# A change to a kernel

A Trainium2 kernel in raw Bass. Each change is traced through the code before it is run; then its result is given, and at the end why.

## The inputs

From the reference program:

~~~python
D_MODEL = 1024
BATCH = 1
SEQ = 128
DEPTH = 2
DEC_BATCH = 1
DEC_SEQ = 128
PAST_LEN = 128
GRID_W = 64
ROPE_THETA = 10000.0
NORM_EPS = 1e-6
Q_BLOCK = 128
RET_HEADS = 4
RET_QK_DIM = 64
RET_V_DIM = 64
RET_CHUNK = 128
DIFF_HEADS = 4
DIFF_QK_DIM = 32
DIFF_V_DIM = 2 * DIFF_QK_DIM
MLA_HEADS = 8
MLA_Q_LORA = 256
MLA_KV_LORA = 128
MLA_NOPE_DIM = 64
MLA_ROPE_DIM = 32
MLA_V_DIM = 64
RET_QK_W = RET_HEADS * RET_QK_DIM
RET_V_W = RET_HEADS * RET_V_DIM
DIFF_QK_W = DIFF_HEADS * 2 * DIFF_QK_DIM
DIFF_V_W = DIFF_HEADS * DIFF_V_DIM
MLA_V_W = MLA_HEADS * MLA_V_DIM
MIX_W = RET_V_W + DIFF_V_W + MLA_V_W
IN_SPLITS = (RET_QK_W, RET_QK_W, RET_V_W, RET_V_W, DIFF_QK_W, DIFF_QK_W, DIFF_V_W, MLA_Q_LORA, MLA_KV_LORA, MLA_ROPE_DIM)
IN_W = sum(IN_SPLITS)
N_EXPERTS = 64
TOP_K = 6
N_GROUPS = 8
TOPK_GROUPS = 4
EXPERT_FF = 256
SHARED_FF = 256
ROUTED_SCALE = 2.5
EXPERT_BLOCK = 128
kernel_name = 'hybrid_ret_diff_mla_moe_dit_step'
~~~

The reference program's inputs, by name, type and shape:

~~~text
x_prompt: float32 [1, 128, 1024]
x_sample: float32 [1, 128, 1024]
cache_diff_k: float32 [1, 2, 4, 128, 64]
cache_diff_v: float32 [1, 2, 4, 128, 64]
cache_mla_ckv: float32 [1, 2, 128, 128]
cache_mla_kpe: float32 [1, 2, 128, 32]
state_ret_fwd: float32 [1, 2, 4, 64, 64]
state_ret_bwd: float32 [1, 2, 4, 64, 64]
c: float32 [1, 1024]
c_ctx: float32 [1024]
w_ada: float32 [2, 1024, 6144]
b_ada: float32 [2, 6144]
norm_mix: float32 [2, 1024]
norm_ffn: float32 [2, 1024]
norm_final: float32 [1024]
w_in: float32 [2, 1024, 2208]
ret_decay_fwd: float32 [2, 4]
ret_decay_bwd: float32 [2, 4]
diff_lambda: float32 [2, 4, 32]
diff_subln: float32 [2, 64]
mla_q_norm: float32 [2, 256]
mla_w_uq: float32 [2, 256, 768]
mla_kv_norm: float32 [2, 128]
mla_w_ukv: float32 [2, 128, 1024]
w_out: float32 [2, 1024, 1024]
router_w: float32 [2, 1024, 64]
router_bias: float32 [2, 64]
exp_w_gate: float32 [2, 64, 1024, 256]
exp_w_up: float32 [2, 64, 1024, 256]
exp_w_down: float32 [2, 64, 256, 1024]
sh_w_gate: float32 [2, 1024, 256]
sh_w_up: float32 [2, 1024, 256]
sh_w_down: float32 [2, 256, 1024]
~~~

## The kernel

This version passes the check below. Parts that the changes do not touch are left out, as marked.

~~~python
import math
from contextlib import ExitStack
import numpy as np
import concourse.bass as bass
from concourse import mybir
F32 = mybir.dt.float32
BF16 = mybir.dt.bfloat16
I32 = mybir.dt.int32
U32 = mybir.dt.uint32
ALU = mybir.AluOpType
ACT = mybir.ActivationFunctionType
AX = mybir.AxisListType
P = 128
D = 1024
NC_ = D // P
G = 2
T = G * P
DEPTH = 2
# ... lines 19 to 23 left out
MLA_H, MLA_N, MLA_R, MLA_V = 8, 64, 32, 64
# ... lines 25 to 27 left out
E = 64
GROUPS = 8
TOP_G, TOP_K = 4, 6
FF = 256
ROUTED_SCALE = 2.5
FIXED = 4
TURNS = 10
QUAD_CAP, PAIR_CAP = 32, 64
ROUNDS = 2 + 2 * TURNS
PER_TURN = 6
COLUMNS = E + PER_TURN
def quad_at(m):
    return FIXED + PER_TURN * m
def pair_at(m):
    return FIXED + PER_TURN * m + 4
# ... lines 43 to 49 stand in the diff
    a[:, 0] = np.eye(P)
    a[:, 1] = 1.0
# ... lines 52 to 70 left out
    a[:, 8] = np.maximum(i[None, :] - i[:, None], 0)
    a[:, 9] = np.maximum(i[:, None] - i[None, :], 0)
# ... lines 73 to 81 stand in the diff
        cap[quad_at(m):quad_at(m) + 4] = QUAD_CAP
        rank[pair_at(m):pair_at(m) + 2] = FIXED + 2 * m + np.arange(2)
        rank[quad_at(m):quad_at(m) + 4] = FIXED + 2 * TURNS + 4 * m + np.arange(4)
    a[:, 12, 16:16 + E] = cap
# ... lines 86 to 94 stand in the diff
        if l == 0:
            out += [("ada", n // 12, n % 12) for n in range(4)]
        if 2 * l in ADA_NORM:
            out.append(("ada", 1, ADA_NORM[2 * l] % 12))
        for k in range(5):
            out.append(("w_in", l, k))
# ... lines 101 to 108 left out
def trunk(nc, t, out):
    ctx = ExitStack()
    with ctx:
        def sb(name, shape, dt=F32):
            return ctx.enter_context(nc.sbuf_tensor(name, shape, dt))
        def sem(name):
            return ctx.enter_context(nc.semaphore(name))
        RING = 4
        gu = sb("gu", [P, RING, 2 * NC_ * FF])
        dn = sb("dn", [P, RING, 2, D])
# ... lines 119 to 124 left out
        b_ada = sb("b_ada", [P, DEPTH, 6, NC_])
        cond = sb("cond", [P, G, NC_])
        condw = sb("condw", [P, NC_, 32])
        mod = sb("mod", [P, DEPTH, 6, NC_, G])
        amp = sb("amp", [P, 2, NC_, G])
        rada = sb("rada", [P, 512])
# ... lines 131 to 151 left out
        def split(ap, *sizes):
            o, parts = 0, []
            for n in sizes:
                parts.append(ap[:, o:o + n])
                o += n
            return parts
# ... lines 158 to 192 left out
        xg = carve(NC_ * P).rearrange("p (c t) -> p c t", c=NC_)
# ... lines 194 to 222 left out
        fifth_gu = xh[:, :, :, :].rearrange("p a c t -> p (a c t)")
        fifth_dn = carve(2 * D).rearrange("p (j n) -> p j n", j=2)
        PS = ctx.enter_context(nc.psum_tensor("PS", [P, 8, 512], F32))
        def C(name, w=P, parts=P):
            return cst[0:parts, CO[name]:CO[name] + w]
        def col(name, w=1):
            o = CO["cols"] + COL[name]
            return cst[:, o:o + w]
# ... lines 231 to 243 left out
        def bc(ap, axis, n):
            u = ap.unsqueeze(axis)
            s = list(u.shape)
# ... lines 247 to 253 stand in the diff
            proj qk_ready rg_exp rv_ready dq_ready dk_ready cq_sq cqn_ready ckv_sq ckvn_ready
            decay_args decay_exps
# ... lines 256 to 262 left out
            zeroed sel_ready gated_ready gathered xg_a xg_b silu_ready hid_ready turned turn_out down_a parts_act parts_dve
            combined
# ... lines 265 to 273 stand in the diff
        starts = [0] + ends[:-1]
        item_slot, expert_slot = {}, []
        for l in range(DEPTH):
            off = 0 if l == 0 else expert_slot[l - 1][1]
# ... lines 278 to 305 stand in the diff
        def ada_here(step, l, k):
            for n in ADA_AT[l][k]:
                step(n)
        def projected(eng, l, k, part):
            if part == 0:
# ... lines 311 to 327 left out
        def chain(eng, own):
            count = [0]
            def link(ins):
                count[0] += 1
                ins.then_inc(own, 1)
                eng.wait_ge(own, count[0])
# ... lines 334 to 338 left out
        def over_flag(eng, l):
            eng.wait_ge(S["flag_ready"], l + 1)
# ... lines 341 to 346 stand in the diff
            o = ov[l]
            with sp.If(over_flag(sp, l) > 0):
                sp.wait_ge(S["up_done"], ROUNDS * (l + 1))
                sp.wait_ge(S["down_done"], ROUNDS * (l + 1))
                with sp.Fori(0, E) as e:
                    sp.wait_ge(o["comb"], e * OW + BEFORE)
                    x = expert_in(sp, l, bass.ds(e, 1))
                    for half, name in enumerate(("gate", "up")):
                        sp.dma_start(gu[:, 0, half * NC_ * FF:(half + 1) * NC_ * FF],
                                     t[f"exp_w_{name}"][l, bass.ds(x, 1)].rearrange("e (p c) n -> (e p) (c n)", c=NC_)
                                     ).then_inc(o["w"], 16)
                    sp.dma_start(dn[:, 0].rearrange("p j n -> p (j n)"),
                                 t["exp_w_down"][l, bass.ds(x, 1)].rearrange("e (p j) n -> (e p) (j n)", j=2)
                                 ).then_inc(o["w"], 16)
                sp.wait_ge(o["comb"], E * OW + BEFORE)
# ... lines 362 to 382 stand in the diff
                    sp.dma_start(dst, src).then_inc(S["small_in"], 16)
                    n_small[0] += 1
# ... lines 385 to 405 left out
            def load(dst, src, s):
                sp.dma_start(dst, src).then_inc(S[s], 16)
            for g, name in enumerate(("c_ctx", "c")):
                src = t[name] if name == "c_ctx" else t[name].rearrange("a d -> (a d)")
# ... lines 410 to 414 left out
            for l in range(DEPTH):
                for n in range(starts[l], ends[l]):
# ... lines 417 to 419 left out
                    if n - starts[l] >= RING:
                        sp.wait_ge(S["weights_used"], n - RING + 1)
                    elif l > 0:
                        sp.wait_ge(S["up_done"], ROUNDS * l - (1 if n - starts[l] < 3 else 0))
# ... lines 424 to 430 stand in the diff
                        src = t["w_in"][l].rearrange("(p c) n -> p c n", c=NC_)[:, :, 512 * it[2]:512 * it[2] + w]
                        dst = gu[:, slot, 0:NC_ * w].rearrange("p (c n) -> p c n", c=NC_)
                        sp.dma_start(dst, src).then_inc(gu_loaded[slot], 16)
                    elif it[0] == "w_out":
# ... lines 435 to 440 left out
                        src = t["w_out"][l, 512 * it[2]:512 * it[2] + 512].rearrange("(k p) n -> p k n", p=P)
                        dst = gu[:, slot, :].rearrange("p (k n) -> p k n", k=4)
                        sp.dma_start(dst, src).then_inc(gu_loaded[slot], 16)
                    elif it[0] == "mla":
                        sp.dma_start(gu[:, slot, 0:UQ].rearrange("p (k n) -> p k n", k=2),
                                     t["mla_w_uq"][l].rearrange("(k p) n -> p k n", p=P)).then_inc(gu_loaded[slot], 16)
                        sp.dma_start(gu[:, slot, UQ:UQ + UKV], t["mla_w_ukv"][l]).then_inc(gu_loaded[slot], 16)
                    else:
                        for half, name in enumerate(("gate", "up")):
                            sp.dma_start(gu[:, slot, half * NC_ * FF:(half + 1) * NC_ * FF],
                                         t[f"sh_w_{name}"][l].rearrange("(p c) n -> p (c n)", c=NC_)
                                         ).then_inc(gu_loaded[slot], 16)
                        if l > 0:
# ... lines 454 to 508 stand in the diff
            pool.memset(condw[:, :, :], 0.0)
            pool.memset(cr[:, :, :], 0.0).then_inc(S["zeroed"], 1)
            for name in ("hid_ready", "parts_dve"):
# ... lines 512 to 534 left out
        def _(act):
# ... lines 536 to 539 left out
            A(condw[:, :, 0:G], cond[:, :, :].rearrange("p g c -> p c g"), ACT.Silu).then_inc(S["cond_ready"], 1)
            settle("cond_ready")
            act.wait_ge(S["turned_x"], 1)
# ... lines 543 to 551 stand in the diff
                for b in range(4):
                    if k == 0:
# ... lines 554 to 558 left out
                A(small[:, 0:T], PS[:, 6, 0:T], ACT.Sqrt, bias=col("eps"), scale=1.0 / D).then_inc(S["std_ready"], 1)
# ... lines 560 to 566 left out
                for c in range(NC_):
                    act.wait_ge(S["xn_ready"], NC_ * k + c + 1)
                    A(hT[:, c, 0:P], xn[:, c, 0:P], ACT.Identity, scale=amp[:, w, c, 0:1],
                      bias=mod[:, l, 3 * w, c, 0:1]).then_inc(S["h_a"], 1)
# ... lines 571 to 581 left out
            for l in range(DEPTH):
# ... lines 583 to 699 left out
                for s in range(3):
                    for g in range(G):
                        if s == 0:
                            act.wait_ge(S["t_h"], 2 * l + g + 1)
                            src = PS[:, 2 * g:2 * g + 2, :].rearrange("p b (c t) -> p (b c) t", c=4)
                        else:
                            act.wait_ge(S["part_d"], 4 * l + 2 * (s - 1) + g + 1)
                            src = rem[:, g].rearrange("p (c t) -> p c t", c=NC_)
# ... lines 708 to 716 left out
                def gated_results(n):
                    half = slice(512 * n, 512 * n + 512)
                    A(yy[:, half], PS[:, 7 - n, :], ACT.Identity, scale=slot_gate[:, 0:1])
                    return A(ypart[0][:, half], PS[:, 7 - n, :], ACT.Identity, scale=slot_gate[:, 0:1])
                def second_part(n):
                    half = slice(512 * n, 512 * n + 512)
# ... lines 723 to 725 left out
                r0, g0 = ROUNDS * l, (ROUNDS + 1) * l
                act.wait_ge(S["gathered"], 2 * g0 + 1)
                A(xg[:, 0:4], PS[:, 4, :].rearrange("p (c t) -> p c t", c=4), ACT.Copy).then_inc(S["xg_a"], 1)
                def hidden_and_parts(m, u):
                    act.wait_ge(S["up_done"], m * 2 + (r0 + u + 1))
                    A(sact, PS[:, 5, 0:FF], ACT.Silu).then_inc(S["silu_ready"], 1)
                    act.wait_ge(S["gathered"], m * 4 + (2 * (g0 + u + 1) + 1))
                    A(xg[:, 0:4], PS[:, 4, :].rearrange("p (c t) -> p c t", c=4), ACT.Copy).then_inc(S["xg_a"], 1)
                    for n in range(2):
                        act.wait_ge(S["down_a" if n == 0 else "down_done"], m * 2 + (r0 + u + 1))
                        gated_results(n).then_inc(S["parts_act"], 1)
                    for n in range(2):
                        act.wait_ge(S["parts_dve"], m * 8 + (4 * (r0 + u) + n + 1 + BEFORE))
                        second_part(n).then_inc(S["parts_act"], 1)
                for u in range(2):
                    hidden_and_parts(0, u)
                with act.Fori(0, TURNS) as m:
                    for u in (2, 3):
                        hidden_and_parts(m, u)
                o = ov[l]
# ... lines 746 to 757 stand in the diff
                                second_part(n).then_inc(o["parts_act"], 1)
            for b in range(4):
                g, half = divmod(b, 2)
                act.wait_ge(S["turned_y"], b + 1)
                A(hT[:, 2 * b:2 * b + 2, :].rearrange("p c t -> p (c t)"), PS[:, 4 + b, :], ACT.Square,
                  accum_out=small[:, 2 * g + half:2 * g + half + 1]).then_inc(S["y_sq"], 1)
            act.wait_ge(S["y_ms"], 1)
            A(small[:, 6:8], small[:, 4:6], ACT.Sqrt, bias=col("eps"), scale=1.0 / D).then_inc(S["y_std"], 1)
# ... lines 766 to 771 left out
        def _(v):
# ... lines 773 to 775 left out
            v.tensor_copy(xT[:, :, P:T], PS[:, 2:4, :].rearrange("p b (c t) -> p (b c) t", c=4)).then_inc(S["xT_d"], 1)
# ... lines 777 to 797 stand in the diff
                    ALU.mult).then_inc(S["amp_ready"], 1)
                settle("amp_ready")
            def norm(k):
                v.wait_ge(S["std_ready"], k + 1)
# ... lines 802 to 805 left out
                def modulated(c):
                    v.wait_ge(S["xn_ready"], NC_ * k + c + 1)
                    ts(hT[:, c, P:T], xn[:, c, P:T], amp[:, w, c, 1:2], mod[:, l, 3 * w, c, 1:2], ALU.mult,
                       ALU.add).then_inc(S["h_d"], 1)
                if k == 0:
# ... lines 811 to 818 stand in the diff
                for c in range(NC_):
# ... lines 820 to 827 stand in the diff
                lam_r = r_lam(l).rearrange("p (a b d) -> p a b d", a=2, b=2)
                prod = small[:, 400:464].rearrange("p (a d) -> p a d", a=2)
                link(tt(prod, lam_r[:, :, 0], lam_r[:, :, 1], ALU.mult))
                v.tensor_reduce(small[:, 298:300], prod, AX.X, ALU.add).then_inc(S["decay_args"], 1)
# ... lines 832 to 836 left out
                for h in range(RET_H):
                    dst = dmat[:, h % 2, h // 2]
# ... lines 839 to 848 left out
            for l in range(DEPTH):
# ... lines 850 to 1046 left out
                for s in range(2):
                    for g in range(G):
                        v.wait_ge(S["part_a"], 6 * l + 2 * s + g + 1)
                        r = rem[:, g].rearrange("p (c t) -> p c t", c=NC_)
                        src = PS[:, 2 * g:2 * g + 2, :].rearrange("p b (c t) -> p (b c) t", c=4) if s == 0 else r
# ... lines 1052 to 1100 left out
                v.tensor_copy(order_i[0:1, l, :], PS[0:1, 4, 192:256]).then_inc(S["order_ready"], 1)
# ... lines 1102 to 1109 left out
                r0, g0, s0_ = ROUNDS * l, (ROUNDS + 1) * l, (ROUNDS + 2) * l
# ... lines 1111 to 1126 left out
                def remainder(n):
                    half = slice(512 * n, 512 * n + 512)
                    return tt(yy[:, half], yy[:, half], ypart[0][:, half], ALU.subtract)
                def third_part(n):
                    half = slice(512 * n, 512 * n + 512)
# ... lines 1132 to 1142 left out
                def hidden_and_parts(m, u, gate_next, choose_after):
                    b = u % 2
                    v.wait_ge(S["silu_ready"], m * 2 + (r0 + u + 1))
                    tt(hh, sact, PS[:, 5, FF:2 * FF], ALU.mult).then_inc(S["hid_ready"], 1)
                    v.wait_ge(S["turned"], m * 2 + (r0 + u + 1))
# ... lines 1148 to 1152 left out
                    v.tensor_copy(xg[:, 4:8], PS[:, 4, :].rearrange("p (c t) -> p c t", c=4)).then_inc(S["xg_b"], 1)
                    for n in range(2):
                        v.wait_ge(S["parts_act"], m * 8 + (4 * (r0 + u) + n + 1))
                        remainder(n).then_inc(S["parts_dve"], 1)
                    for n in range(2):
                        v.wait_ge(S["parts_act"], m * 8 + (4 * (r0 + u) + n + 3))
                        third_part(n).then_inc(S["parts_dve"], 1)
# ... lines 1160 to 1168 left out
                with v.If(over_flag(v, l) > 0):
                    with v.Fori(0, E) as e:
                        for w in range(OW):
                            v.wait_ge(o["comb"], e * OW + (w + BEFORE))
                            p_ap = pos.rearrange("p e g -> p (e g)")[:, bass.ds(e * 2, 2)]
                            w_ap = wgt.rearrange("p e g -> p (e g)")[:, bass.ds(e * 2, 2)]
                            cap = cst[:, bass.ds(e + (CO["cols"] + COL["cap"]), 1)]
                            ts(fl[:, 0:2], p_ap, cap, float(-P * w), ALU.subtract, ALU.add).then_inc(o["sel"], 1)
                            v.wait_ge(o["sel"], e * (3 * OW) + (3 * w + 1))
# ... lines 1178 to 1188 stand in the diff
                                remainder(n).then_inc(o["parts_dve"], 1)
                            for n in range(2):
                                v.wait_ge(o["parts_act"], e * (4 * OW) + (4 * w + n + 3))
                                third_part(n).then_inc(o["parts_dve"], 1)
# ... lines 1193 to 1202 left out
            tt(small[:, 4:6], small[:, 0:4:2], small[:, 1:4:2], ALU.add).then_inc(S["y_ms"], 1)
# ... lines 1204 to 1212 left out
        def _(pe):
            mmul = pe.matmul
            def turn(dst, src, parts=P):
# ... lines 1216 to 1223 left out
            def turn_caches():
# ... lines 1225 to 1230 left out
                for l in range(DEPTH):
                    turn(PS[:, 5, l * P:l * P + P], cl[:, l])
                for l in range(DEPTH):
                    ins = turn(PS[0:MLA_QK, 5, (2 + l) * P:(3 + l) * P], cr[:, l])
                ins.then_inc(S["turned_x"], 1)
            def piece(it):
# ... lines 1237 to 1267 stand in the diff
                        pe.wait_ge(S["sq_ready"], 4 * k + c // 2 + 1)
# ... lines 1269 to 1275 stand in the diff
                        pe.wait_ge(S["h_a"], NC_ * fresh + k + 1)
                        pe.wait_ge(S["h_d"], NC_ * fresh + k + 1)
                    ins = mmul(PS[0:lhs(k).shape[-1], bank, o:o + rhs(k).shape[-1]], lhs(k), rhs(k), start=(k == 0),
                               stop=(k == NC_ - 1))
                return ins
            for l in range(DEPTH):
                norm(2 * l)
                if l == 0:
                    pe.wait_ge(S["cond_ready"], 1)
                    pe.wait_ge(S["std_ready"], 1)
# ... lines 1286 to 1289 left out
                def wcol(w, a, n, width=512):
                    wv = w[:, 0:NC_ * width].rearrange("p (c n) -> p c n", c=NC_)
# ... lines 1292 to 1356 left out
                for g in range(G):
                    for m in range(2):
                        for b in range(2):
                            hp = slice(64 * b, 64 * b + 64)
# ... lines 1361 to 1364 left out
                for m in range(2):
                    for b in range(2):
                        hp = slice(64 * b, 64 * b + 64)
# ... lines 1368 to 1426 left out
                wv = w_ukv.rearrange("p (h n) -> p h n", h=MLA_H)[:, :, MLA_N:]
# ... lines 1428 to 1439 left out
                def scores(u):
# ... lines 1441 to 1445 left out
                    for c in range(2):
                        for r in range(4):
                            dst = PS[:, r, c * 256:c * 256 + nk * P]
# ... lines 1449 to 1525 left out
                pe.wait_ge(S["std_ready"], 2 * l + 2)
# ... lines 1527 to 1542 left out
                mmul(PS[0:2, 4, 192:256], cst[0:E, CO["cols"] + COL["i"]:CO["cols"] + COL["i"] + 2], chosen, start=True,
                     stop=True)
                pe.wait_ge(S["turned_masks"], l + 1)
# ... lines 1546 to 1552 stand in the diff
                def shared_down(quarter):
                    for c in (2 * quarter, 2 * quarter + 1):
                        for j in range(2):
                            ins = mmul(PS[:, c // 2, (c % 2) * T:(c % 2) * T + T], wd[:, j, c], shh[:, j],
# ... lines 1557 to 1559 left out
                pe.wait_ge(S["order_ready"], l + 1)
# ... lines 1561 to 1564 left out
                mmul(PS[:, 4, 2 * E:3 * E], C("ones"), mask[:, 1], start=False, stop=True).then_inc(S["rank_done"], 1)
                shared_down(1)
                r0, g0 = ROUNDS * l, (ROUNDS + 1) * l
                def gather(b, half):
                    for c in range(4 * half, 4 * half + 4):
                        for g in range(G):
                            for s in range(3):
                                ins = mmul(PS[:, 4, (c % 4) * P:(c % 4) * P + P], h3[:, g, s, c], onehot[b][:, g],
                                           start=(g == 0 and s == 0), stop=(g == 1 and s == 2))
                    return ins
                def scatter():
                    for c in range(NC_):
                        for y in ypart:
                            part = y.rearrange("p (t c) -> p c t", c=NC_)[:, c]
# ... lines 1579 to 1581 left out
                def turn_pair(b):
                    for j in range(2):
                        turn(PS[:, 6, j * P:j * P + P], hh.rearrange("p (t j) -> p j t", j=2)[:, j])
                    for g in range(G):
                        mmul(PS[:, 6, (2 + g) * P:(3 + g) * P], onehot[b][:, g], identb, start=True, stop=True)
                    for g in range(G):
                        ins = mmul(PS[:, 5, 0:2], gated[:, g], C("ones", 2), start=(g == 0), stop=(g == 1))
                    return ins
                pe.wait_ge(S["sel_ready"], (ROUNDS + 2) * l + 1)
                gather(0, 0).then_inc(S["gathered"], 1)
                shared_down(2)
# ... lines 1593 to 1612 stand in the diff
                    if u == 0:
                        pe.wait_ge(S["zeroed"], l + 2)
                    scatter()
                    pe.wait_ge(S["hid_ready"], m * 2 + (r0 + u + 1 + BEFORE))
                    pe.wait_ge(S["gated_ready"], m * 2 + (g0 + u + 1))
                    turn_pair(b).then_inc(S["turned"], 1)
# ... lines 1619 to 1647 stand in the diff
                pe.wait_ge(S["xg_b"], (ROUNDS + 1) * (l + 1))
                with pe.If(over_flag(pe, l) > 0):
                    with pe.Fori(0, E) as e:
# ... lines 1651 to 1675 stand in the diff
            for g in range(G):
                for c in range(NC_):
                    if g == 0 and c % 2 == 0:
                        pe.wait_ge(S["x_bank"], x_banks(2 * DEPTH - 1) + c // 2 + 1)
                    ins = turn(PS[:, 4 + 2 * g + c // 4, (c % 4) * P:(c % 4) * P + P], xT[:, c, g * P:g * P + P])
# ... lines 1681 to 1700 left out
~~~

## The check

Each version is built for the chip and then run in the instruction-level simulator with its race detector on. The run must end, and the outputs must be finite and agree with the reference within bounds. A version can fail by a data race, a semaphore race, a deadlock, NaN or inf, wrong values, a read of memory that it has not written, or a refusal by the build. The simulator fills memory that was never written with NaN and refuses most reads of bytes that still belong to an earlier tile.

## Change 1, to the kernel above

~~~diff
--- before.py
+++ after.py
@@ -43,7 +43,7 @@
 CONSTS = ["ident", "ones", "rot_d", "rot_m", "cos_d", "sin_d", "cos_m", "sin_m", "fwd", "bwd", "before", "iota", "cols",
           "order"]
 CO = {n: P * i for i, n in enumerate(CONSTS)}
-COL = {"i+1": 0, "C-i": 1, "C-1-i": 2, "i": 3, "eps": 4, "sel": 5, "first": 7, "cap": 16}
+COL = {"i+1": 0, "C-i": 1, "C-1-i": 2, "i": 3, "eps": 4, "sel": 5, "first": 13, "cap": 16}
 def shape_constants():
     a = np.zeros((P, len(CONSTS), P), np.float32)
     i = np.arange(P)
@@ -73,9 +73,11 @@
     a[:, 10] = i[:, None] < i[None, :]
     a[:, 11] = i[None, :]
     a[:, 12, 0], a[:, 12, 1], a[:, 12, 2], a[:, 12, 3], a[:, 12, 4] = i + 1, P - i, P - 1 - i, i, EPS
-    a[:, 12, 5], a[:, 12, 6] = i % 32 == 0, i % 32 == 1
+    for j in range(4):
+        for g in range(G):
+            a[32 * j + g, 12, 5 + (j // 2) * 4 + g * 2 + j % 2] = 1.0
     first = np.maximum(FIXED - i, 0) * 1e6 + (P - i)
-    a[:, 12, 7] = first
+    a[:, 12, 13] = first
     cap = np.full(E, PAIR_CAP)
     rank = np.arange(E)
     for m in range(TURNS):
@@ -86,9 +88,10 @@
     a[:, 13, 0:E], a[:, 13, E:2 * E] = first[:E], rank
     return a.reshape(P, len(CONSTS) * P)
 ADA_AT = [[[4], [5], [6], [7], [8], [9], [10, 11], [12], [13], [14, 15]],
-          [[], [], [], [], [18], [19], [20, 21], [22], [], [23]]]
-ADA_NORM = {1: 16, 2: 17}
-ADA_BY = [16, 24]
+          [[], [], [], [17], [18], [19], [20, 21], [22], [], [23]]]
+ADA_NORM = {2: 16}
+ADA_BY = [4, 6]
+THIRD = 2048
 def stream_items():
     out = []
     for l in range(DEPTH):
@@ -247,7 +250,8 @@
             s[axis] = n
             return u.to_broadcast(s)
         names = """const_in x_in mod_in small_in gain_in router_in router_done weights_used store_done
-            up_done down_done sh_down order_ready fifth_gu_in fifth_dn_in
+            gate_done up_done down_done sh_down order_ready sh_dn_in fixed_dn_in
+            quad_gate_in quad_up_in quad_dn_in pair_gate_in pair_up_in pair_dn_in
             cond_ready turned_x xT_a xT_d setup_evict_a setup_evict_d caches_placed
             ada_r ada_sel ada_mod
             sq_ready ss_ready std_ready xn_ready h_a h_d amp_ready
@@ -265,9 +269,8 @@
             turned_y y_sq y_ms y_std y_done act_own dve_own""".split()
         S = {n: sem(n) for n in names}
         gu_loaded = [sem(f"gu_loaded{j}") for j in range(RING)]
-        dn_loaded = [sem(f"dn_loaded{j}") for j in range(RING)]
         ov = [{n: sem(f"over{l}_{n}") for n in
-               "w sel gath xg up silu hid turn out down parts_act parts_dve comb".split()} for l in range(DEPTH)]
+               "w sel pe xg silu hid out parts_act parts_dve comb".split()} for l in range(DEPTH)]
         items = stream_items()
         number = {it: n for n, it in enumerate(items)}
         ends = [number[("shared", l, 0)] + 1 for l in range(DEPTH)]
@@ -278,28 +281,22 @@
             for n in range(starts[l], ends[l]):
                 item_slot[n] = (off + n - starts[l]) % RING
             expert_slot.append([(off + ends[l] - starts[l] + j) % RING for j in range(RING)])
-        loaded_at, cum, dcum = {}, [0] * RING, [0] * RING
-        gu_base, dn_base, shared_dn = [], [], []
+        loaded_at, cum, fixed_at = {}, [0] * RING, []
         for l in range(DEPTH):
             for n in range(starts[l], ends[l]):
                 cum[item_slot[n]] += 32 if items[n][0] in ("shared", "mla") else 16
                 loaded_at[items[n]] = cum[item_slot[n]]
-            dcum[RING - 1] += 16
-            shared_dn.append(dcum[RING - 1])
-            for j in range(RING):
+            for j in range(FIXED):
                 cum[expert_slot[l][j]] += 32
-                dcum[j] += 16
-            gu_base.append([cum[expert_slot[l][j]] for j in range(RING)])
-            dn_base.append(list(dcum))
-            for j in range(RING):
-                cum[expert_slot[l][j]] += 32 * TURNS * (2 if j == 0 else 1)
-                dcum[j] += 16 * TURNS * (2 if j == 0 else 1)
+            fixed_at.append([cum[expert_slot[l][j]] for j in range(FIXED)])
         UQ, UKV = 2 * MLA_H * MLA_QK, MLA_H * (MLA_N + MLA_V)
         def w_ada_view(it):
             _, l, q = it
-            return t["w_ada"][l].rearrange("(p c) n -> p c n", c=NC_)[:, :, q * 512:(q + 1) * 512]
+            third, quarter = divmod(q, 4)
+            return t["w_ada"][l].rearrange("(p c) n -> p c n", c=NC_)[:, 2 * quarter:2 * quarter + 2,
+                                                                      third * THIRD:(third + 1) * THIRD]
         items_ada = [("ada", n // 12, n % 12) for n in range(12 * DEPTH)]
-        ada_first = (0, 4, 16)
+        ada_flushed = (0, 4, 16)
         stores_in_layer = 6
         small_total = 16 * (4 + 4 * DEPTH + DEPTH * 7)
         mod_total = 16 * 3 * DEPTH
@@ -341,6 +338,7 @@
             return eng.value_load(flag_i[0:1, l:l + 1], min_val=0, max_val=1)
         BEFORE = 1
         OW = 2
+        GATHERED, UPPED, TURNED, DOWNED, PE_STEPS = 1, 3, 4, 5, 6
         def expert_in(sp, l, at):
             return sp.value_load(order_i[0:1, l, at], min_val=0, max_val=E - 1)
         def over_loads(sp, l):
@@ -362,21 +360,33 @@
         block = ctx.enter_context(nc.Block())
         @block.sync
         def _(sp):
-            def load_gu(j, l, x):
+            def gate_or_up(l, x, half):
+                return t[f"exp_w_{('gate', 'up')[half]}"][l, bass.ds(x, 1)].rearrange("e (p c) n -> (e p) (c n)", c=NC_)
+            def down(l, x):
+                return t["exp_w_down"][l, bass.ds(x, 1)].rearrange("e (p j) n -> (e p) (j n)", j=2)
+            def gu_block(j, l, half):
+                whole = gu[:, expert_slot[l][j], :] if j < RING else fifth_gu
+                return whole[:, half * NC_ * FF:(half + 1) * NC_ * FF]
+            def dn_block(j):
+                return (dn[:, j] if j < RING else fifth_dn).rearrange("p j n -> p (j n)")
+            def load_fixed(j, l):
                 slot = expert_slot[l][j]
-                for half, name in enumerate(("gate", "up")):
-                    src = t[f"exp_w_{name}"][l, bass.ds(x, 1)].rearrange("e (p c) n -> (e p) (c n)", c=NC_)
-                    dst = gu[:, slot, half * NC_ * FF:(half + 1) * NC_ * FF]
-                    sp.dma_start(dst, src).then_inc(gu_loaded[slot], 16)
-            def load_dn(j, l, x):
-                src = t["exp_w_down"][l, bass.ds(x, 1)].rearrange("e (p j) n -> (e p) (j n)", j=2)
-                sp.dma_start(dn[:, j].rearrange("p j n -> p (j n)"), src).then_inc(dn_loaded[j], 16)
-            def load_fifth_half(l, x, half):
-                src = t[f"exp_w_{('gate', 'up')[half]}"][l, bass.ds(x, 1)].rearrange("e (p c) n -> (e p) (c n)", c=NC_)
-                sp.dma_start(fifth_gu[:, half * NC_ * FF:(half + 1) * NC_ * FF], src).then_inc(S["fifth_gu_in"], 16)
-            def load_fifth_dn(l, x):
-                src = t["exp_w_down"][l, bass.ds(x, 1)].rearrange("e (p j) n -> (e p) (j n)", j=2)
-                sp.dma_start(fifth_dn.rearrange("p j n -> p (j n)"), src).then_inc(S["fifth_dn_in"], 16)
+                for half in range(2):
+                    sp.dma_start(gu_block(j, l, half), gate_or_up(l, j, half)).then_inc(gu_loaded[slot], 16)
+            def load_fixed_dn(j, l):
+                sp.dma_start(dn_block(j), down(l, j)).then_inc(S["fixed_dn_in"], 16)
+            def load_quad(j, l, x, part):
+                if part == 2:
+                    sp.dma_start(dn_block(j), down(l, x)).then_inc(S["quad_dn_in"], 16)
+                else:
+                    sp.dma_start(gu_block(j, l, part), gate_or_up(l, x, part)
+                                 ).then_inc(S["quad_up_in" if part else "quad_gate_in"], 16)
+            def load_pair(j, l, x, part):
+                if part == 2:
+                    sp.dma_start(dn_block(j), down(l, x)).then_inc(S["pair_dn_in"], 16)
+                else:
+                    sp.dma_start(gu_block(j, l, part), gate_or_up(l, x, part)
+                                 ).then_inc(S["pair_up_in" if part else "pair_gate_in"], 16)
             def small_loads():
                 n_small = [0]
                 def load(dst, src):
@@ -424,7 +434,7 @@
                     slot = item_slot[n]
                     if it[0] == "ada":
                         src = w_ada_view(it)
-                        dst = gu[:, slot, :].rearrange("p (c n) -> p c n", c=NC_)
+                        dst = gu[:, slot, :].rearrange("p (c n) -> p c n", c=2)
                         sp.dma_start(dst, src).then_inc(gu_loaded[slot], 16)
                     elif it[0] == "w_in":
                         w = min(512, IN_W - 512 * it[2])
@@ -454,55 +464,46 @@
                             sp.wait_ge(S["down_done"], ROUNDS * l)
                         sp.dma_start(dn[:, RING - 1].rearrange("p j n -> p (j n)"),
                                      t["sh_w_down"][l].rearrange("(p j) n -> p (j n)", j=2)
-                                     ).then_inc(dn_loaded[RING - 1], 16)
+                                     ).then_inc(S["sh_dn_in"], 16)
                 for j in range(FIXED):
                     sp.wait_ge(S["weights_used"], ends[l] - RING + j + 1)
-                    load_gu(j, l, j)
+                    load_fixed(j, l)
                     if j == 1:
-                        load_dn(0, l, 0)
-                        load_dn(1, l, 1)
+                        load_fixed_dn(0, l)
+                        load_fixed_dn(1, l)
                     if j == 2:
-                        load_dn(2, l, 2)
-                r0 = ROUNDS * l
+                        load_fixed_dn(2, l)
+                r0, used = ROUNDS * l, [S[n] for n in ("gate_done", "up_done", "down_done")]
                 sp.wait_ge(S["order_ready"], l + 1)
-                x = expert_in(sp, l, slice(pair_at(0), pair_at(0) + 1))
-                load_fifth_half(l, x, 0)
-                load_fifth_half(l, x, 1)
-                load_fifth_dn(l, x)
+                xf = expert_in(sp, l, slice(pair_at(0), pair_at(0) + 1))
+                for part in range(3):
+                    load_pair(RING, l, xf, part)
                 sp.wait_ge(S["sh_down"], l + 1)
-                load_dn(3, l, 3)
-                for h in range(2):
-                    xs = [expert_in(sp, l, slice(quad_at(0) + j, quad_at(0) + j + 1)) for j in (2 * h, 2 * h + 1)]
-                    sp.wait_ge(S["up_done"], r0 + h + 1)
-                    for j in range(2):
-                        load_gu(2 * h + j, l, xs[j])
-                    sp.wait_ge(S["down_done"], r0 + h + 1)
-                    for j in range(2):
-                        load_dn(2 * h + j, l, xs[j])
+                load_fixed_dn(3, l)
+                xs = [expert_in(sp, l, slice(quad_at(0) + j, quad_at(0) + j + 1)) for j in range(4)]
+                xp = expert_in(sp, l, slice(pair_at(0) + 1, pair_at(0) + 2))
+                for part in range(3):
+                    for j in range(4):
+                        if j % 2 == 0:
+                            sp.wait_ge(used[part], r0 + j // 2 + 1)
+                        load_quad(j, l, xs[j], part)
+                for part in range(3):
+                    sp.wait_ge(used[part], r0 + 3)
+                    load_pair(0, l, xp, part)
                 with sp.Fori(0, TURNS - 1) as m:
-                    xp = expert_in(sp, l, bass.ds(m * PER_TURN + (pair_at(0) + 1), 1))
                     xs = [expert_in(sp, l, bass.ds(m * PER_TURN + (quad_at(1) + j), 1)) for j in range(4)]
                     xf = expert_in(sp, l, bass.ds(m * PER_TURN + pair_at(1), 1))
-                    sp.wait_ge(S["up_done"], m * 2 + (r0 + 3))
-                    load_gu(0, l, xp)
-                    for j in range(1, 4):
-                        load_gu(j, l, xs[j])
-                    sp.wait_ge(S["down_done"], m * 2 + (r0 + 3))
-                    load_dn(0, l, xp)
-                    for j in range(1, 4):
-                        load_dn(j, l, xs[j])
-                    sp.wait_ge(S["up_done"], m * 2 + (r0 + 4))
-                    load_gu(0, l, xs[0])
-                    for half in range(2):
-                        load_fifth_half(l, xf, half)
-                    sp.wait_ge(S["down_done"], m * 2 + (r0 + 4))
-                    load_dn(0, l, xs[0])
-                    load_fifth_dn(l, xf)
-                xp = expert_in(sp, l, slice(E - 1, E))
-                sp.wait_ge(S["up_done"], r0 + ROUNDS - 1)
-                load_gu(0, l, xp)
-                sp.wait_ge(S["down_done"], r0 + ROUNDS - 1)
-                load_dn(0, l, xp)
+                    xp = expert_in(sp, l, bass.ds(m * PER_TURN + (pair_at(1) + 1), 1))
+                    for part in range(3):
+                        sp.wait_ge(used[part], m * 2 + (r0 + 3))
+                        for j in range(1, 4):
+                            load_quad(j, l, xs[j], part)
+                        sp.wait_ge(used[part], m * 2 + (r0 + 4))
+                        load_quad(0, l, xs[0], part)
+                    for part in range(3):
+                        load_pair(RING, l, xf, part)
+                        sp.wait_ge(used[part], m * 2 + (r0 + 5))
+                        load_pair(0, l, xp, part)
                 over_loads(sp, l)
         @block.gpsimd
         def _(pool):
@@ -543,9 +544,11 @@
             A(xT[:, :, 0:P], PS[:, 0:2, :].rearrange("p b (c t) -> p (b c) t", c=4), ACT.Copy).then_inc(S["xT_a"], 1)
             settle("xT_a")
             def ada(n):
+                if n % 4 < 3:
+                    return
                 act.wait_ge(S["weights_used"], number[items_ada[n]] + 1)
-                if n >= 1:
-                    act.wait_ge(S["ada_sel"], n)
+                if n > 3:
+                    act.wait_ge(S["ada_sel"], n // 4)
                 A(rada[:, :], PS[:, 7, :], ACT.Copy).then_inc(S["ada_r"], 1)
                 settle("ada_r")
             def norm(k):
@@ -746,12 +749,12 @@
                 with act.If(over_flag(act, l) > 0):
                     with act.Fori(0, E) as e:
                         for w in range(OW):
-                            act.wait_ge(o["gath"], e * (2 * OW) + (2 * w + 1))
+                            act.wait_ge(o["pe"], e * (PE_STEPS * OW) + (PE_STEPS * w + GATHERED))
                             A(xg[:, 0:4], PS[:, 4, :].rearrange("p (c t) -> p c t", c=4), ACT.Copy).then_inc(o["xg"], 1)
-                            act.wait_ge(o["up"], e * OW + (w + 1))
+                            act.wait_ge(o["pe"], e * (PE_STEPS * OW) + (PE_STEPS * w + UPPED))
                             A(sact, PS[:, 5, 0:FF], ACT.Silu).then_inc(o["silu"], 1)
                             for n in range(2):
-                                act.wait_ge(o["down"], e * (2 * OW) + (2 * w + n + 1))
+                                act.wait_ge(o["pe"], e * (PE_STEPS * OW) + (PE_STEPS * w + DOWNED + n))
                                 gated_results(n).then_inc(o["parts_act"], 1)
                             for n in range(2):
                                 act.wait_ge(o["parts_dve"], e * (4 * OW) + (4 * w + n + 1 + BEFORE))
@@ -777,21 +780,19 @@
             settle("xT_d")
             v.wait_ge(S["xT_a"], 1)
             v.wait_ge(S["const_in"], 48)
-            def ada(n):
-                la, q = divmod(n, 12)
-                half = q % 2
-                hp = slice(64 * half, 64 * half + 64)
-                v.wait_ge(S["ada_sel"], n + 1)
-                tt(mod[hp, la, q // 2], PS[hp, 6, 0:16].rearrange("p (c g) -> p c g", g=G),
-                   bc(b_ada[hp, la, q // 2], 2, G), ALU.add).then_inc(S["ada_mod"], 1)
+            def ada(third):
+                la, q = divmod(third, 3)
+                v.wait_ge(S["ada_sel"], third + 1)
+                tt(mod[:, la, 2 * q:2 * q + 2], PS[:, 6, 0:32].rearrange("p (c s g) -> p s c g", s=2, g=G),
+                   bc(b_ada[:, la, 2 * q:2 * q + 2], 3, G), ALU.add).then_inc(S["ada_mod"], 1)
                 settle("ada_mod")
             def ada_lag(l, k):
                 for n in ADA_AT[l][k]:
-                    if n not in ada_first:
-                        ada(n - 1)
+                    if n % 4 == 0 and n not in ada_flushed:
+                        ada(n // 4 - 1)
             def amplify(k):
                 l, w = divmod(k, 2)
-                v.wait_ge(S["ada_mod"], (4, 16, 16, 24)[k])
+                v.wait_ge(S["ada_mod"], (1, 4, 4, 6)[k])
                 if k >= 2:
                     v.wait_ge(S["h_a"], NC_ * (k - 1))
                 stt(amp[:, w], mod[:, l, 3 * w + 1], 1.0, bc(gains[:, 2 * w + l], 2, G), ALU.add,
@@ -811,8 +812,7 @@
                     for c in range(NC_):
                         normed(c)
                     v.wait_ge(S["mod_in"], mod_total)
-                    for n in range(4):
-                        ada(n)
+                    ada(0)
                     amplify(0)
                 else:
                     normed(0)
@@ -820,8 +820,6 @@
                     if k > 0 and c + 1 < NC_:
                         normed(c + 1)
                     modulated(c)
-                if k in ADA_NORM and ADA_NORM[k] not in ada_first:
-                    ada(ADA_NORM[k] - 1)
             def lam_init_of(l):
                 return 0.8 - 0.6 * math.exp(-0.3 * l)
             def prepare(l):
@@ -1178,11 +1176,11 @@
                             tt(onehot[0], bc(C("iota"), 1, G), bc(fl[:, 0:2], 2, P), ALU.is_equal).then_inc(o["sel"], 1)
                             v.wait_ge(o["sel"], e * (3 * OW) + (3 * w + 2))
                             tt(gated, onehot[0], bc(w_ap, 2, P), ALU.mult).then_inc(o["sel"], 1)
-                            v.wait_ge(o["gath"], e * (2 * OW) + (2 * w + 2))
+                            v.wait_ge(o["pe"], e * (PE_STEPS * OW) + (PE_STEPS * w + GATHERED + 1))
                             v.tensor_copy(xg[:, 4:8], PS[:, 4, :].rearrange("p (c t) -> p c t", c=4)).then_inc(o["xg"], 1)
                             v.wait_ge(o["silu"], e * OW + (w + 1))
                             tt(hh, sact, PS[:, 5, FF:2 * FF], ALU.mult).then_inc(o["hid"], 1)
-                            v.wait_ge(o["turn"], e * OW + (w + 1))
+                            v.wait_ge(o["pe"], e * (PE_STEPS * OW) + (PE_STEPS * w + TURNED))
                             turned_out().then_inc(o["out"], 1)
                             for n in range(2):
                                 v.wait_ge(o["parts_act"], e * (4 * OW) + (4 * w + n + 1))
@@ -1237,31 +1235,31 @@
                 n = number[it]
                 pe.wait_ge(gu_loaded[item_slot[n]], loaded_at[it])
                 return gu[:, item_slot[n], :]
-            def ada_select(n):
-                half = (n % 12) % 2
-                pe.wait_ge(S["ada_r"], n + 1)
-                if n >= 1:
-                    pe.wait_ge(S["ada_mod"], n)
+            def ada_select(third):
+                pe.wait_ge(S["ada_r"], third + 1)
+                if third > 0:
+                    pe.wait_ge(S["ada_mod"], third)
                 for c in range(NC_):
-                    ins = mmul(PS[64 * half:64 * half + 64, 6, 2 * c:2 * c + 2],
-                               rada[:, :].rearrange("p (t c) -> p c t", c=NC_)[:, c], col("sel", 2), start=True, stop=True)
+                    for half in range(2):
+                        ins = mmul(PS[64 * half:64 * half + 64, 6, 4 * c:4 * c + 4],
+                                   rada[:, :].rearrange("p (t c) -> p c t", c=NC_)[:, c], col("sel", 8)[:, half:8:2],
+                                   start=True, stop=True)
                 ins.then_inc(S["ada_sel"], 1)
-            def ada(n, flush=False, norm=None):
+            def ada(n, flush=False):
                 w = piece(items_ada[n])
-                if n >= 1:
-                    pe.wait_ge(S["ada_r"], n)
-                wv = w.rearrange("p (c n) -> p c n", c=NC_)
-                for kk in range(2):
+                third, quarter = divmod(n, 4)
+                if quarter == 0 and third > 0:
+                    pe.wait_ge(S["ada_r"], third)
+                wv = w.rearrange("p (c n) -> p c n", c=2)
+                for c in range(2):
                     for j in range(4):
-                        k = 2 * j + kk
-                        ins = mmul(PS[32 * j:32 * j + 32, 7, :], condw[:, k, :], wv[:, k], start=(kk == 0), stop=(kk == 1))
+                        ins = mmul(PS[32 * j:32 * j + 32, 7, :], condw[:, 2 * quarter + c, :], wv[:, c, 512 * j:512 * j + 512],
+                                   start=(quarter == 0 and c == 0), stop=(quarter == 3 and c == 1))
                 ins.then_inc(S["weights_used"], 1)
-                if n not in ada_first:
-                    if norm is not None:
-                        pe.wait_ge(S["std_ready"], norm + 1)
-                    ada_select(n - 1)
+                if quarter == 0 and n not in ada_flushed:
+                    ada_select(third - 1)
                 if flush:
-                    ada_select(n)
+                    ada_select(third)
             def norm(k):
                 for c in range(NC_):
                     if c % 2 == 0:
@@ -1269,7 +1267,7 @@
                     ins = mmul(PS[:, 6, 0:T], C("ones"), hT[:, c], start=(c == 0), stop=(c == NC_ - 1))
                 ins.then_inc(S["ss_ready"], 1)
                 if k in ADA_NORM:
-                    ada(ADA_NORM[k], norm=k)
+                    ada(ADA_NORM[k])
             def project(bank, o, lhs, rhs, fresh=None):
                 for k in range(NC_):
                     if fresh is not None:
@@ -1546,7 +1544,7 @@
                 for a in range(4):
                     ins = mmul(PS[:, 4, 256 + E * a:256 + E * a + E], turned_in[:, a], chosen, start=True, stop=True)
                 ins.then_inc(S["sorted"], 1)
-                pe.wait_ge(dn_loaded[RING - 1], shared_dn[l])
+                pe.wait_ge(S["sh_dn_in"], 16 * (l + 1))
                 pe.wait_ge(S["sh_h"], l + 1)
                 pe.wait_ge(S["part_a"], 6 * l + 6)
                 wd = dn[:, RING - 1].rearrange("p j (t c) -> p j c t", c=NC_)
@@ -1593,20 +1591,21 @@
                 shared_down(3).then_inc(S["sh_down"], 1)
                 pe.wait_ge(S["xg_a"], g0 + 1)
                 gather(0, 1).then_inc(S["gathered"], 1)
-                def ring_gu(j):
-                    return gu[:, expert_slot[l][j], :].rearrange("p (u k n) -> p k u n", u=2, k=NC_)
-                def expert_round(m, u, gus, dns):
+                def halves(whole):
+                    return whole.rearrange("p (u k n) -> p u k n", u=2, k=NC_)
+                def expert_round(m, u, gus, dns, gates_in, ups_in, downs_in):
                     b, w = u % 2, P // len(gus)
                     pe.wait_ge(S["xg_b"], m * 2 + (g0 + u + 1))
                     pe.wait_ge(S["xg_a"], m * 2 + (g0 + u + 1))
                     pe.wait_ge(S["hid_ready"], m * 2 + (r0 + u + BEFORE))
-                    for _, loaded, count in gus:
-                        pe.wait_ge(loaded, count)
-                    for k in range(NC_):
-                        for h, (weights, _, _) in enumerate(gus):
-                            ins = mmul(PS[w * h:w * h + w, 5, :], xg[:, k, w * h:w * h + w], weights[:, k],
-                                       start=(k == 0), stop=(k == NC_ - 1))
-                    ins.then_inc(S["up_done"], 1)
+                    for half, loads in enumerate((gates_in, ups_in)):
+                        for loaded, count in loads:
+                            pe.wait_ge(loaded, count)
+                        for k in range(NC_):
+                            for h, weights in enumerate(gus):
+                                ins = mmul(PS[w * h:w * h + w, 5, FF * half:FF * half + FF], xg[:, k, w * h:w * h + w],
+                                           weights[:, half, k], start=(k == 0), stop=(k == NC_ - 1))
+                        ins.then_inc(S["up_done" if half else "gate_done"], 1)
                     pe.wait_ge(S["sel_ready"], m * 2 + ((ROUNDS + 2) * l + u + 2))
                     gather(1 - b, 0).then_inc(S["gathered"], 1)
                     pe.wait_ge(S["parts_dve"], m * 8 + (4 * (r0 + u) + BEFORE))
@@ -1619,29 +1618,27 @@
                     pe.wait_ge(S["xg_a"], m * 2 + (g0 + u + 2))
                     gather(1 - b, 1).then_inc(S["gathered"], 1)
                     pe.wait_ge(S["turn_out"], m * 2 + (r0 + u + 1))
-                    for _, loaded, count in dns:
-                        pe.wait_ge(loaded, count)
+                    pe.wait_ge(*downs_in)
                     for n in range(2):
                         for j in range(2):
-                            for h, (weights, _, _) in enumerate(dns):
+                            for h, weights in enumerate(dns):
                                 ins = mmul(PS[w * h:w * h + w, 7 - n, :], hidT[:, j * P + w * h:j * P + w * h + w],
                                            weights[:, j, 512 * n:512 * n + 512], start=(j == 0), stop=(j == 1))
                         ins.then_inc(S["down_a" if n == 0 else "down_done"], 1)
-                gl, dl = [gu_loaded[s] for s in expert_slot[l]], dn_loaded
-                gb, db = gu_base[l], dn_base[l]
+                slots = [halves(gu[:, expert_slot[l][j], :]) for j in range(RING)] + [halves(fifth_gu)]
+                downs = [dn[:, j] for j in range(RING)] + [fifth_dn]
                 for u in range(2):
-                    expert_round(0, u, [(ring_gu(j), gl[j], gb[j]) for j in (2 * u, 2 * u + 1)],
-                                 [(dn[:, j], dl[j], db[j]) for j in (2 * u, 2 * u + 1)])
+                    js = (2 * u, 2 * u + 1)
+                    expert_round(0, u, [slots[j] for j in js], [downs[j] for j in js],
+                                 [(gu_loaded[expert_slot[l][j]], fixed_at[l][j]) for j in js], [],
+                                 (S["fixed_dn_in"], 16 * (FIXED * l + 3 + u)))
+                t0 = TURNS * l + 1
                 with pe.Fori(0, TURNS) as m:
-                    expert_round(m, 2, [(ring_gu(0), gl[0], m * 64 + (gb[0] + 32))] +
-                                 [(ring_gu(j), gl[j], m * 32 + (gb[j] + 32)) for j in range(1, 4)],
-                                 [(dn[:, 0], dl[0], m * 32 + (db[0] + 16))] +
-                                 [(dn[:, j], dl[j], m * 16 + (db[j] + 16)) for j in range(1, 4)])
-                    fifth = fifth_gu.rearrange("p (u k n) -> p k u n", u=2, k=NC_)
-                    expert_round(m, 3, [(fifth, S["fifth_gu_in"], m * 32 + 32 * (TURNS * l + 1)),
-                                        (ring_gu(0), gl[0], m * 64 + (gb[0] + 64))],
-                                 [(fifth_dn, S["fifth_dn_in"], m * 16 + 16 * (TURNS * l + 1)),
-                                  (dn[:, 0], dl[0], m * 32 + (db[0] + 32))])
+                    expert_round(m, 2, slots[0:4], downs[0:4], [(S["quad_gate_in"], m * 64 + 64 * t0)],
+                                 [(S["quad_up_in"], m * 64 + 64 * t0)], (S["quad_dn_in"], m * 64 + 64 * t0))
+                    expert_round(m, 3, [slots[4], slots[0]], [downs[4], downs[0]],
+                                 [(S["pair_gate_in"], m * 32 + 32 * t0)], [(S["pair_up_in"], m * 32 + 32 * t0)],
+                                 (S["pair_dn_in"], m * 32 + 32 * t0))
                 pe.wait_ge(S["parts_dve"], 4 * r0 + 4 * ROUNDS + BEFORE)
                 scatter()
                 o = ov[l]
@@ -1651,25 +1648,25 @@
                         for w in range(OW):
                             pe.wait_ge(o["sel"], e * (3 * OW) + (3 * w + 3))
                             pe.wait_ge(o["xg"], e * (2 * OW) + (2 * w + BEFORE))
-                            gather(0, 0).then_inc(o["gath"], 1)
+                            gather(0, 0).then_inc(o["pe"], 1)
                             pe.wait_ge(o["xg"], e * (2 * OW) + (2 * w + 1 + BEFORE))
-                            gather(0, 1).then_inc(o["gath"], 1)
+                            gather(0, 1).then_inc(o["pe"], 1)
                             pe.wait_ge(o["xg"], e * (2 * OW) + (2 * w + 2 + BEFORE))
                             pe.wait_ge(o["hid"], e * OW + (w + BEFORE))
                             pe.wait_ge(o["w"], e * 48 + 48)
                             guv = gu[:, 0, :].rearrange("p (u k n) -> p k u n", u=2, k=NC_)
                             for k in range(NC_):
                                 ins = mmul(PS[:, 5, :], xg[:, k], guv[:, k], start=(k == 0), stop=(k == NC_ - 1))
-                            ins.then_inc(o["up"], 1)
+                            ins.then_inc(o["pe"], 1)
                             pe.wait_ge(o["hid"], e * OW + (w + 1 + BEFORE))
                             pe.wait_ge(o["parts_dve"], e * (4 * OW) + (4 * w + BEFORE))
-                            turn_pair(0).then_inc(o["turn"], 1)
+                            turn_pair(0).then_inc(o["pe"], 1)
                             pe.wait_ge(o["out"], e * OW + (w + 1))
                             for n in range(2):
                                 for j in range(2):
                                     ins = mmul(PS[:, 7 - n, :], hidT[:, j * P:j * P + P],
                                                dn[:, 0, j, 512 * n:512 * n + 512], start=(j == 0), stop=(j == 1))
-                                ins.then_inc(o["down"], 1)
+                                ins.then_inc(o["pe"], 1)
                             pe.wait_ge(o["parts_dve"], e * (4 * OW) + (4 * w + 4 + BEFORE))
                             scatter().then_inc(o["comb"], 1)
                 mmul(PS[:, 6, 0:2], ident, col("sel", 2), start=True, stop=True).then_inc(S["combined"], 1)
~~~

### Trace

1. Hunks, in order.
- Constants: `COL["first"]` 7 to 13, and `sel` widens from 2 to 8 columns (5 to 12).
- `ADA_AT`/`ADA_NORM`/`ADA_BY`: item 16 moves to norm 2, item 17 to `ADA_AT[1][3]`; `ADA_BY` becomes [4, 6].
- Semaphores: `dn_loaded` and the `fifth_*` pair go; `gate_done`, `sh_dn_in`, `fixed_dn_in` and six quad/pair ones come; the overflow set folds four into `pe`.
- Counts: `gu_base`, `dn_base` and `shared_dn` give way to `fixed_at`.
- `w_ada_view`: a quarter of the rows by 2048 columns.
- SP loads: separate gate, up and down parts on shared semaphores.
- ACT, DVE and PE `ada`: four items accumulate in bank 7, one select per third into bank 6.
- `expert_round`: gate and up halves run separately in bank 5.
- Overflow path: waits move to `o["pe"]`.

2. Constants. `sel` has ones at row 32j+g, column (j//2)*4 + g*2 + j%2, at most 7, so columns 5 to 12. `first` at 13 and `cap` from 16 are clear of it. `col("sel", 2)` in the final `combined` matmul only feeds a result at `PS[:, 6, 0:2]` whose values no printed line uses.

3. Does ada arithmetic keep its layout? One item is [128, 2, 2048] fp32, 4096 elements, exactly one `gu` slot. Row index is p*8+c, with c = 2*quarter+c, and `condw[:, 2 * quarter + c, :]` matches. Column tile j takes columns 512j to 512j+511. In the select, half h uses sel columns h, h+2, h+4, h+6, which pick j = h and j = 2+h for g = 0, 1. Output column 4c+2s+g at partition 64h+t comes from column 512(2s+h)+8t+c = 1024s + 8(64h+t) + c. DVE writes that to `mod[:, la, 2q+s, c, g]`, which is the (p c) layout. The values are right. The tensor_tensor reads one PSUM input with three free dims and one SBUF input, and the bias broadcast has shape [128, 2, 8, 2].

4. Does accumulation across items survive? `start` occurs at quarter 0, c 0, in each 32-partition tile. The PSUM page's `first_mm` clears only the bank's bits in the quadrants written, so four tiles are independent. Quarters 1 to 3 add. Other uses of bank 7 between quarters would sit in omitted lines; the printed ones (down projections) fall after item 15 and before item 16, since 16 moved to norm 2. Nothing printed breaks it.

5. Ada counts. ACT acts on n = 3, 7, 11, 15, 19, 23. PE at n = 4 needs `ada_r` 1, at n = 8 needs 2. Select(1) runs at n = 8, needs `ada_r` 2 and `ada_mod` 1; DVE `ada(1)` follows at n = 8 in `ada_lag`. ACT n = 11 waits `ada_sel` 2, met there. Item 20 gives select(4) and DVE `ada(4)`. Thirds 3 and 5 are flushed; their DVE halves are in omitted lines that `ADA_BY` 4 and 6 fit. `amplify` thresholds (1, 4, 4, 6): norm 2 needs layer 1 chunks 0 and 1, third 3, count 4. The dropped `std_ready` wait goes with a select that no longer occurs at norm 2, since 16 is in `ada_flushed`.

6. Bank 5 split. Gate writes columns 0 to 255, then up starts at 256 with `start` again. That clears bits, not the finished gate data. ACT waits `up_done`, so no reader touches bank 5 between the halves. Shapes: `weights[:, half, k]` is [128, 256].

7. Quad semaphores. Layer 0, turn 0: four gate loads, 64; PE waits 64*t0 = 64. Turn 1 loads j = 1 to 3 after `gate_done` ≥ 3, which the quad round increments after its own wait. So no later load can count towards the earlier wait. Middle trip m = 4: PE waits 320, all five batches issued so far. Last: 640. Layer 1 starts at 704, with the previous 640 consumed. Up and down parts behave the same through `up_done` and `down_done`.

8. Pair semaphores. Turn 0: fifth slot at `order_ready`, slot 0 after `used[part]` ≥ 3; PE waits 32. Turn 1's fifth gate is issued after `gate_done` ≥ 4, the pair round's own increment. No early mixing. The SP order quad, then pair, never waits on a round whose loads come later: `used` 5 needs quad turn 1, whose twelve loads are already issued. No cycle.

9. Overflow. PE increments `o["pe"]` six times per w: gathers 1 and 2, up 3, turn 4, down 5 and 6. Waits use +1, +2, +3, +4, +5+n. All increments come from PE instructions in order. Closed.

10. Shared down: `sh_dn_in` has one load per layer, wait 16*(l+1). Closed. Fixed gate/up waits are `fixed_at`, the total issued on the slot. Closed.

11. Fixed down: does the wait cover exactly what is issued? SP issues `load_fixed_dn(0)`, `(1)`, `(2)` before `order_ready`, all on `S["fixed_dn_in"]`, total 48. Then `sp.wait_ge(S["sh_down"], l + 1)` and `load_fixed_dn(3, l)`, total 64. PE round 0 waits `16 * (FIXED * l + 3 + u)` = 48, round 1 waits 64.

12. Is load 3 ordered after PE's wait for 48? It is gated by `sh_down` alone, which PE increments at `shared_down(3)`, before round 0 begins. After that, PE still has a gather, gate, up, another gather, the scatter and `turn_pair` before `pe.wait_ge(*downs_in)`. So SP may put load 3 in flight before PE reaches that wait. SP has no wait on `fixed_dn_in` between load 2 and load 3.

13. Consequence: the Trainium skill's DMA page says that each DMA's 16 comes as separate engine completions, that completion is not FIFO per issuing engine, and that two in-flight DMAs sharing a semaphore can let a wait pass before the earlier one landed. Here 48 of a possible 64 can be made of parts of loads 0, 1, 2 and 3, with `dn[:, 0]` or `dn[:, 1]` unfinished. The removed code had `dn_loaded[j]`, one semaphore per slot, so this exposure is new. Layer 1 repeats it at 112 of 128. Does another wait save it? `turn_out` and the others in round 0 do not depend on the down loads. Nothing closes it.

14. Weighing. Ada arithmetic, quad and pair counts and overflow steps hold on the printed lines. The fault is the wait for 48 on `fixed_dn_in`, which unordered increments of load 3 can meet. It exists in program structure whatever the timing, so a race detector should report a semaphore race in layer 0, round 0. The remaining doubt is whether the detector treats DMAs issued on one queue as completing in order. Forecast: semaphore race.

Verdict before the run: it fails with a semaphore race (chance of passing: 24 in 100).

### Result

The version failed with a semaphore race.

~~~text
SemaphoreRace: PE (I-4435) waits for semaphore $115 fixed_dn_in >= 48, which can be met by SP (I-147) (incremented it to 16), SP (I-148) (incremented it to 32), SP (I-152) (incremented it to 48) and also by SP (I-148) (incremented it to 32), SP (I-152) (incremented it to 48), SP (I-174) (incremented it to 64): on hardware the wait may pass after either.
~~~

## Trying a fix

Steps 12 and 13 found this fault. I-147, I-148 and I-152 are loads 0, 1 and 2 on `fixed_dn_in`; I-174 is load 3, able to replace I-147 in the count of 48. A wait for loads 0 to 2 before it orders its increment.

~~~diff
--- before.py
+++ after.py
@@ -480,4 +480,5 @@
                     load_pair(RING, l, xf, part)
                 sp.wait_ge(S["sh_down"], l + 1)
+                sp.wait_ge(S["fixed_dn_in"], 16 * (FIXED * l + 3))
                 load_fixed_dn(3, l)
                 xs = [expert_in(sp, l, slice(quad_at(0) + j, quad_at(0) + j + 1)) for j in range(4)]
~~~

SP now issues load 3 only after counts 48 and 112, so its increments follow all those that round 0 counts. The three loads are already issued and wait on nothing later, so no deadlock arises. The quad and pair batches each follow the PE wait for the batch before. The remaining risk is a second fault behind the first, in layer 1's ada groups or in left-out lines. Chance of passing: 85 in 100.

The patched version passed the check.

The pass confirms that load 3 on `fixed_dn_in` was the only fault the check met; the patched version was not run on a chip. The SP wait cures it in both layers, at 48 and 112. It gives up the overlap of load 3 with loads 0 to 2, and the quad loads behind it on SP wait too. Giving load 3 a semaphore of its own, with round 1 waiting on it, would keep both overlaps (not run). The instruction numbers are matched to loads by inference.

## Why change 1 failed

An increment that a wait did not count is safe if it is ordered after that wait or after the increments the wait counted. Load 3's was ordered after neither. The Trainium skill's page "DMA: Bandwidth & Descriptors" says that completion is not FIFO per issuing engine. Before the change `dn_loaded[j]` gave each slot its own count. By that page, on a chip round 0 could multiply with an unfinished `dn[:, 0]` or `dn[:, 1]` (not run).

The trace in hindsight. Steps 11 to 13 decided it: load 3 is held back only by waits that are met before PE reaches its own.

Step 4 is false in "fall after item 15 and before item 16": layer 1's down projections come after item 23, and the final `turn` also writes bank 7, since 4 + 2 + 1 = 7. Step 12's "gated by `sh_down` alone" is too strong, as `sp.wait_ge(S["order_ready"], l + 1)` stands before it on SP; the race is unaffected.

The message settles step 14's doubt: DMAs issued by SP are not taken to finish in issue order. Steps 4 and 5 rested partly on left-out lines; the patched version keeps that ada code and passes.

To carry over. When per-buffer DMA semaphores are merged into one, check for each wait that a further load on that semaphore is issued only after the wait passes or after the loads it counts have landed; issue order on one queue does not make a partial count mean the earliest loads.
